# A change to a kernel

A Trainium2 kernel in Tile for eight cores. Each change is traced through the code before it is run; then its result is given, and at the end why.

## The inputs

From the reference program:

~~~python
D_MODEL = 2048
BATCH = 1
SEQ = 256
DEPTH = 2
CHUNK = 64
Q_BLOCK = 128
ROPE_THETA = 10000.0
EPS = 1e-6
NEG = -1e30
D_MIX = D_MODEL
D_FF = 4 * D_MODEL
A_HEADS = 4
A_DQK = D_MIX // 16
A_DV = 2 * A_DQK
A_WIDTH = A_HEADS * A_DV
B_GROUPS = 4
B_CH = D_MIX // 16
B_WIDTH = B_GROUPS * B_CH
B_BLOCK = 128
C_HEADS = 4
C_DH = D_MIX // 16
C_WIDTH = C_HEADS * C_DH
IDX_HEADS = 8
IDX_DH = D_MIX // 32
TOPK_MAX = 256
IN_SIZES = (
    A_HEADS * 2 * A_DQK,
    A_HEADS * 2 * A_DQK,
    A_HEADS * A_DV,
    B_WIDTH,
    B_WIDTH,
    C_WIDTH,
    C_WIDTH,
    C_WIDTH,
    IDX_HEADS * IDX_DH,
    IDX_DH,
    IDX_HEADS,
)
N_IN = sum(IN_SIZES)
kernel_name = "hybrid_diffattn_gmlp_dsa_trunk"
_drawn_inputs = setup_float32
def setup_float32(seed: int = 0) -> dict:
    key = jax.random.key(0)
    ks = jax.random.split(key, 17)
    def nrm(k, shape, s):
        return jax.random.normal(k, shape, jnp.float32) * s
    L = DEPTH
    return {
        "x": nrm(ks[0], (BATCH, SEQ, D_MODEL), 1.0),
        "c": nrm(ks[1], (BATCH, D_MODEL), 1.0),
        "w_mod": nrm(ks[2], (L, D_MODEL, 6 * D_MODEL), 0.5 * D_MODEL ** -0.5),
        "b_mod": nrm(ks[3], (L, 6 * D_MODEL), 0.01),
        "w_in": nrm(ks[4], (L, D_MODEL, N_IN), D_MODEL ** -0.5),
        "w_out": nrm(ks[5], (L, D_MIX, D_MODEL), D_MIX ** -0.5),
        "a_qnorm": 1.0 + nrm(ks[6], (L, A_DQK), 0.05),
        "a_knorm": 1.0 + nrm(ks[7], (L, A_DQK), 0.05),
        "a_lambda": nrm(ks[8], (L, 4, A_DQK), 0.1),
        "a_subln": 1.0 + nrm(ks[9], (L, A_DV), 0.05),
        "b_vnorm": 1.0 + nrm(ks[10], (L, B_WIDTH), 0.05),
        "b_ws": nrm(ks[11], (L, B_GROUPS, B_BLOCK, B_BLOCK), B_BLOCK ** -0.5),
        "b_bias": 1.0 + nrm(ks[12], (L, B_GROUPS, B_BLOCK), 0.1),
        "c_qnorm": 1.0 + nrm(ks[13], (L, C_DH), 0.05),
        "c_knorm": 1.0 + nrm(ks[14], (L, C_DH), 0.05),
        "w_ff1": nrm(ks[15], (L, D_MODEL, D_FF), D_MODEL ** -0.5),
        "w_ff2": nrm(ks[16], (L, D_FF, D_MODEL), D_FF ** -0.5),
    }
def setup_float32(seed=0):
    import zlib
    import numpy as np
    out = dict(_drawn_inputs(seed))
    spreads = {}
    factors = {'a_qnorm': 8.0,
     'a_knorm': 8.0,
     'a_subln': 4.952,
     'b_vnorm': 8.0,
     'b_bias': 3.747,
     'c_qnorm': 8.0,
     'c_knorm': 8.0}
    for name, (base, spread) in spreads.items():
        noise = np.random.default_rng([zlib.crc32(name.encode()), seed]).standard_normal(out[name].shape)
        drawn = base * np.exp(spread * noise) if base else spread * noise
        out[name] = __import__('jax').numpy.asarray(drawn.astype(out[name].dtype))
    for name, factor in factors.items():
        out[name] = (out[name] * factor).astype(out[name].dtype)
    return out
def setup_inputs():
    return {k: jnp.asarray(v).astype(jnp.bfloat16) for k, v in setup_float32(0).items()}
~~~

## The kernel

This version passes the check below. Parts that the changes do not touch are left out, as marked.

~~~python
import math
import numpy as np
import concourse.bass as bass
import concourse.tile as tile
from concourse import mybir
BF = mybir.dt.bfloat16
H = mybir.dt.float16
F = mybir.dt.float32
AF = mybir.ActivationFunctionType
ALU = mybir.AluOpType
AX = mybir.AxisListType
EPS = 1e-6
NEG = -1e30
G = [list(range(8))]
SC = 128 ** -0.5
DEPTH = 3
NOSYNC = mybir.DependencyInfo(mybir.DependencyClass.NoSync, mybir.DependencyReason.DATA)
SYNC = mybir.DependencyInfo(mybir.DependencyClass.Sync, mybir.DependencyReason.DATA)
def input_shard_spec():
    ax = ("core_a", "core_b", "hbm")
    return {
        "x": (None, None, ax),
        "w_out": (None, None, ax),
        "w_ff1": (None, None, ax),
        "w_ff2": (None, ax, None),
    }
def _rope_half(dim):
    inv = (1.0 / (np.float32(10000.0) ** (np.arange(0, dim, 2, dtype=np.float32) / np.float32(dim)))).astype(np.float32)
    ang = (np.arange(256, dtype=np.float32)[:, None] * inv[None, :]).astype(np.float32)
    return np.cos(ang).astype(np.float32), np.sin(ang).astype(np.float32)
def kernel(tc, ins, outs):
    nc = tc.nc
    V, S, P, T = nc.vector, nc.scalar, nc.gpsimd, nc.tensor
# ... lines 34 to 38 left out
    with tc.sbuf_pool(name="const", bufs=1) as cp, tc.sbuf_pool(name="wts", bufs=9) as wp, \
# ... lines 40 to 43 left out
        def mmt(name):
            return pmm.tile([128, 512], F, name=name, tag="mm")
        def smt(name, shape=(128, 512), dt=F):
            return psm.tile(list(shape), dt, name=name, tag="sm")
        c16 = cp.tile([16, 128], BF, name="c16")
        nc.sync.dma_start(out=c16[:], in_=ins["c"][0].rearrange("(k p) -> k p", p=128))
        xs = op.tile([128, 2, 256], BF, name="xs", tag="iT")
# ... lines 51 to 54 left out
        bm = cp.tile([12, 2, 128], BF, name="bm")
        bmv = ins["b_mod"].rearrange("l (i d) -> (l i) d", d=2048)
        chain = []
        fz = cp.tile([1, 2], BF, name="fz")
        def fence(t):
            nc.sync.dma_start(out=fz[:], in_=t[0:1, 0:2])
        def wload(out, in_, depth=DEPTH):
            i = nc.sync.dma_start(out=out, in_=in_)
            chain.append(i)
            if len(chain) > depth:
                tc.add_manual_dep(i.ins, chain[-1 - depth].ins.name, SYNC)
        def by_role(A, I0, I1, D):
            with tc.If(pid < 4) as c:
                A()
            with c.Else():
                with tc.If(pid < 6) as c2:
                    with tc.If(pid < 5) as c3:
                        I0()
                    with c3.Else():
                        I1()
                with c2.Else():
                    D()
        def load_mod(l, ch):
            t = mp.tile([128, 4096], BF, name=f"wm{l}_{ch}", tag="m")
            v = t[:].rearrange("p (k e) -> p k e", k=16)
            src = ins["w_mod"][l].rearrange("(k p) n -> p k n", p=128)
            for q in range(2):
                wload(v[:, q * 8:(q + 1) * 8, :], src[:, q * 8:(q + 1) * 8, bass.ds(psp * 256 + ch * 2048, 256)])
            return v
        def load_win(l):
            ts = [wp.tile([128, 4096], BF, name=f"wi{l}_{q}", tag="w") for q in range(4)]
# ... lines 86 to 88 left out
            for q in range(4):
                rows = src[:, q * 4:(q + 1) * 4, :]
                def ld(a, g, n, c0, stride, off):
                    v = rows[:, :, c0:c0 + g * stride].rearrange("p k (g n) -> p k g n", g=g)
                    nc.sync.dma_start(out=vs[q][:, :, a:a + g * n].rearrange("p k (g n) -> p k g n", g=g), in_=v[:, :, :, bass.ds(off, n)])
                if q >= 2:
                    fence(ts[q - 2])
                with tc.If(psp < 4) as c:
                    for z in range(2):
                        v = rows[:, 2 * z:2 * z + 2, 0:3072].rearrange("p k (g n) -> p k g n", g=3)
                        for kk in range(2):
                            nc.sync.dma_start(out=vs[q][:, 2 * z + kk, 0:768].rearrange("p (g n) -> p g n", g=3), in_=v[:, kk, :, bass.ds(hd * 256, 256)])
                with c.Else():
                    with tc.If(psp < 6) as c2:
                        nc.sync.dma_start(out=vs[q][:, :, 0:584], in_=rows[:, :, 5632:6216])
                        for i in range(2):
# ... lines 105 to 114 left out
        def load_wout(l):
            t = wop.tile([128, 4096], BF, name=f"wo{l}", tag="wo")
            v = t[:].rearrange("p (k e) -> p k e", k=16)
            src = ins["w_out"][l].rearrange("(k p) n -> p k n", p=128)
            for q in range(2):
                wload(v[:, q * 8:(q + 1) * 8, :], src[:, q * 8:(q + 1) * 8, :])
            return v
        def load_ff1(l):
            src = ins["w_ff1"][l].rearrange("(k p) n -> p k n", p=128)
            vs = []
            for q in range(4):
                t = wp.tile([128, 4096], BF, name=f"f1{l}_{q}", tag="w")
                v = t[:].rearrange("p (k e) -> p k e", k=8)
                for z in range(2):
                    k0 = (q % 2) * 8 + z * 4
                    wload(v[:, z * 4:(z + 1) * 4, :], src[:, k0:k0 + 4, (q // 2) * 512:(q // 2 + 1) * 512], 2 - l)
                vs.append(v)
            return vs
        def load_ff2(l):
            src = ins["w_ff2"][l].rearrange("(k p) n -> p k n", p=128)
            vs = []
            for q in range(4):
                t = wp.tile([128, 4096], BF, name=f"f2{l}_{q}", tag="w")
                v = t[:].rearrange("p (k e) -> p k e", k=8)
                for z in range(2):
                    wload(v[:, z * 4:(z + 1) * 4, :], src[:, z * 4:(z + 1) * 4, q * 512:(q + 1) * 512], 2 - l)
                vs.append(v)
            return vs
        def load_small():
            pb = lambda a: a[(slice(None),) * len(a.shape)].partition_broadcast(128)
            def A():
                nc.sync.dma_start(out=gq[:, 0, :, :], in_=pb(ins["a_qnorm"]))
                nc.sync.dma_start(out=gq[:, 1, :, :], in_=pb(ins["a_knorm"]))
                nc.sync.dma_start(out=sub[:], in_=pb(ins["a_subln"]))
                nc.sync.dma_start(out=alam[:], in_=pb(ins["a_lambda"]))
            def B():
                nc.sync.dma_start(out=vg[:], in_=pb(ins["b_vnorm"][:, bass.ds(hd * 128, 128)]))
                nc.sync.dma_start(out=bws[:], in_=ins["b_ws"][:, bass.ds(hd, 1)].rearrange("l o i j -> i (l o) j"))
                nc.sync.dma_start(out=bbi[:], in_=pb(ins["b_bias"][:, bass.ds(hd, 1), :].rearrange("l o i -> l (o i)")))
            def D():
                nc.sync.dma_start(out=gq[:, 0, :, :], in_=pb(ins["c_qnorm"]))
                nc.sync.dma_start(out=gq[:, 1, :, :], in_=pb(ins["c_knorm"]))
            with tc.If(psp < 4) as c:
                A()
            with c.Else():
                B()
                with tc.If(psp >= 6):
                    D()
        wm, win, wo, f1, f2 = {}, {}, {}, {}, {}
        ropef = cp.tile([128, 2, 192], F, name="ropef")
        gq = cp.tile([128, 2, 2, 128], BF, name="gq")
        sub = op.tile([128, 2, 256], BF, name="sub", tag="g2")
        alam = op.tile([128, 2, 4, 128], BF, name="alam", tag="g1")
        vg = cp.tile([128, 2, 128], BF, name="vg")
        bws = cp.tile([128, 2, 128], BF, name="bws")
        bbi = cp.tile([128, 2, 128], BF, name="bbi")
        wm[0, 0], wm[0, 1] = load_mod(0, 0), load_mod(0, 1)
        nc.sync.dma_start(out=bm[:], in_=bmv[:, bass.ds(psp * 256, 256)].rearrange("q (h p) -> q h p", p=128))
        nc.scalar.dma_start(out=ropef[:], in_=tab_d[:].rearrange("(b p) e -> p b e", p=128))
        win[0] = load_win(0)
        for ch in range(2, 4):
            wm[0, ch] = load_mod(0, ch)
        wo[0] = load_wout(0)
        for ch in range(4, 6):
            wm[0, ch] = load_mod(0, ch)
        f1[0] = load_ff1(0)
        f2[0] = load_ff2(0)
        pid = nc.partition_id()
        p4, p5 = (pid + 4) & 7, (pid + 3) & 7
        onesf = cp.tile([128, 128], F, name="onesf")
        V.memset(onesf[:], 1.0)
        idf = cp.tile([128, 128], F, name="idf")
        P.memset(idf[:], 0.0)
        P.affine_select(out=idf[:], in_=idf[:], compare_op=ALU.not_equal, fill=1.0, base=0, pattern=[[-1, 128]], channel_multiplier=1)
        idb = cp.tile([128, 128], BF, name="idb")
        V.tensor_copy(idb[:], idf[:])
        idh = cp.tile([128, 128], H, name="idh")
        V.tensor_copy(idh[:], idf[:])
        sel = cp.tile([128, 128], F, name="sel")
        V.memset(sel[:], 0.0)
        V.memset(sel[:].rearrange("p (a b) -> p a b", b=32)[:, :, 0:1], 1.0)
        mkl = cp.tile([128, 128], BF, name="mkl")
        V.memset(mkl[:], 0.0)
        V.memset(mkl[0:1, 0:64], 1.0)
        mkr = cp.tile([128, 128], BF, name="mkr")
        V.memset(mkr[:], 0.0)
        V.memset(mkr[0:1, 64:128], NEG)
        epsc = cp.tile([128, 2], F, name="epsc")
        V.memset(epsc[:, 0:1], EPS)
        V.memset(epsc[:, 1:2], -2.0 * 0.7978845608028654)
        cz = cp.tile([128, 16, 32], H, name="cz")
        V.memset(cz[:], 0.0)
        shz = cp.tile([128, 16, 32], H, name="shz")
        V.memset(shz[:], 0.0)
        onesh = cp.tile([128, 128], H, name="onesh")
        V.memset(onesh[:], 1.0)
        ikz = cp.tile([128, 4, 64], H, name="ikz")
        P.memset(ikz[:], 0.0)
        mmsg = [cp.tile([128, 386 - 2 * b], H, name=f"mmsg{b}") for b in range(2)]
        msk = [cp.tile([128, 128 * (b + 1)], BF, name=f"msk{b}") for b in range(2)]
        for b in range(2):
            P.memset(mmsg[b][:], 0.0)
            P.memset(msk[b][:], 0.0)
        cf = op.tile([16, 128], F, name="cf", tag="pe")
        V.tensor_copy(cf[:], c16[:])
        ce = op.tile([16, 128], F, name="ce", tag="on")
        V.tensor_scalar(ce[:], cf[:], -1.0, 80.0, op0=ALU.mult, op1=ALU.min)
        S.activation(ce[:], ce[:], AF.Exp)
        V.tensor_scalar_add(ce[:], ce[:], 1.0)
        V.reciprocal(ce[:], ce[:])
        V.tensor_tensor(cf[:], cf[:], ce[:], op=ALU.mult)
        ch2 = op.tile([16, 2, 128], H, name="ch2", tag="scr")
# ... lines 227 to 232 left out
        bmT = cp.tile([128, 12, 2], F, name="bmT")
# ... lines 234 to 237 left out
        xT = cp.tile([128, 2, 256], F, name="xT")
# ... lines 239 to 243 left out
        modc = [cp.tile([128, 6, 2], F, name=f"modc{l}") for l in range(2)]
        osc = [cp.tile([128, 2, 2], F, name=f"osc{l}") for l in range(2)]
        def mod_mm(l, pr, wv, tag="mev"):
            ps = mmt(f"pm{l}{pr}")
            for c in range(2):
                for kt in range(16):
                    j = kt % 4
                    T.matmul(ps[32 * j:32 * j + 32, c * 256:(c + 1) * 256], lhsT=cz[:, kt, :], rhs=wv[c][:, kt, :],
                             start=(kt < 4), stop=(kt >= 12), tile_position=(0, 32 * j))
            ev = op.tile([128, 512], F, name=f"mev{l}{pr}", tag=tag)
            S.copy(ev[:], ps[:])
            return ev
        def mod_fin(l, pr, ev):
            p2 = smt(f"pm2{l}{pr}", (128, 2, 2))
            for c in range(2):
                for h in range(2):
                    T.matmul(p2[:, c, h:h + 1], lhsT=ev[:, c * 256 + h * 128:c * 256 + (h + 1) * 128], rhs=onesf[:, 0:1],
                             start=True, stop=True)
            V.tensor_tensor(modc[l][:, 2 * pr:2 * pr + 2, :], p2[:], bmT[:, l * 6 + 2 * pr:l * 6 + 2 * pr + 2, :], op=ALU.add)
            if pr == 0:
                V.tensor_scalar_add(osc[l][:, 0, :], modc[l][:, 1, :], 1.0)
            if pr == 2:
                V.tensor_scalar_add(osc[l][:, 1, :], modc[l][:, 4, :], 1.0)
        def mod_pair(l, pr, wv):
            mod_fin(l, pr, mod_mm(l, pr, wv))
        sends = []
        def in_order():
            for i in reversed(nc.cur_bb.bb.instructions):
                if "HostgenTrigger" in type(i).__name__ and i.name not in sends:
                    if sends:
                        tc.add_manual_dep(i, sends[-1], NOSYNC)
                    sends.append(i.name)
                    return
            assert False
        def allgather(dst, src, st):
            with tc.collective(replica_groups=G, shared_outs=[dst], sems=1, stream=st) as cc:
                cc.remote_dma_broadcast_einops(dst, src, remote_sem=cc.sems[0], repeat="R p f -> S p R f")
                in_order()
                cc.wait_inc(cc.sems[0], 16, acquire=[dst])
        def alltoall(dst, src, st):
            with tc.collective(replica_groups=G, shared_outs=[dst], sems=1, stream=st) as cc:
                cc.remote_dma_broadcast_einops(dst, src, remote_sem=cc.sems[0], rearrange="R p S f -> S p R f")
                in_order()
                cc.wait_inc(cc.sems[0], 16, acquire=[dst])
        def y_msg(l, b, which, shl=None):
            base = 512 if which == 0 else 256
            W = base + 2 + (4 if shl is not None else 0)
            return ap.tile([128, W // 2], F, name=f"ym{l}{b}{which}", tag=f"ym{which}"), W, base
        def y_pre(l, b, which, shl=None, msg=None):
            mf, W, base = y_msg(l, b, which, shl) if msg is None else msg
            m = mf[:].bitcast(H)
            xb = xT[:, :, b * 128:(b + 1) * 128]
            sq = op.tile([128, 2, 128], F, name=f"sq{l}{b}{which}", tag="sq")
# ... lines 297 to 308 left out
        def y_ssq(l, b, which, pre):
            mf, sq, W, base = pre
            pq = smt(f"pq{l}{b}{which}", (128, 1))
            for j in range(2):
                T.matmul(pq[:], lhsT=sq[:, j, :], rhs=onesf[:, 0:1], start=(j == 0), stop=(j == 1))
            S.copy(mf[:, base // 2:base // 2 + 1], pq[:])
        def y_send(l, b, which, pre):
            mf, W, base = pre[0], pre[-2], pre[-1]
            y = ap.tile([128, 8, W // 2], F, name=f"yr{l}{b}{which}", tag="yr0" if which == 0 else "rcv")
            allgather(y[:], mf[:], b)
            return y, y[:].rearrange("p r w -> p (r w)").bitcast(H).rearrange("p (r w) -> p r w", r=8)
        def y_post(l, b, which, pre):
            y_ssq(l, b, which, pre)
            return y_send(l, b, which, pre)
        def norms(y, l, b, which):
            base = 512 if which == 0 else 256
            f = y[0]
            ss = ap.tile([128, 4], F, name=f"ss{l}{b}{which}", tag="ss")
            V.reduce_sum(ss[:, 0:1], f[:, :, base // 2:base // 2 + 1].rearrange("p r o -> p (r o)"), axis=AX.X)
            S.activation(ss[:, 0:1], ss[:, 0:1], AF.Ln, scale=1.0 / 2048, bias=epsc[:, 0:1])
            S.activation(ss[:, 1:2], ss[:, 0:1], AF.Exp, scale=-0.5)
            return ss
        def put_shift(view, base, n):
            for i in range(2):
                if i < n:
                    V.tensor_copy(shz[:, :, i:i + 1].rearrange("p (r j) o -> p r (j o)", j=2), view[:, :, base + 2 * i:base + 2 * i + 2])
                else:
                    V.memset(shz[:, :, i:i + 1], 0.0)
        def shift_mm(ps, off, n, wv):
            for kt in range(16):
                j = kt % 4
                T.matmul(ps[32 * j:32 * j + 32, off:off + n], lhsT=shz[:, kt, :], rhs=wv(kt),
                         start=(kt < 4), stop=(kt >= 12), tile_position=(0, 32 * j))
        def shift_steps(l, ranges, out):
# ... lines 343 to 350 left out
            for ps, (a, e) in zip(pss, ranges):
                n = e - a
                sv = op.tile([128, 2, 512], H, name=f"sv{l}{a}", tag=f"sev{a > 0}")
# ... lines 354 to 356 left out
        def shift_in_b(l, parts):
            for a, e, sv in parts:
                n = e - a
                pb = mmt(f"pshb{l}{a}")
                for i in range(2):
                    T.matmul(pb[:, 0:n], lhsT=onesh[:], rhs=sv[:, i, 0:n], start=(i == 0), stop=(i == 1))
                S.copy(shb[:, a:e], pb[:, 0:n])
        def touch(pss):
            for ps in pss:
                T.matmul(ps[:, 0:1], lhsT=idh[:], rhs=idh[:, 0:1], start=True, stop=True)
        def adv(g, n):
            for _ in range(n):
                next(g, None)
        def shift_ff(l, bk):
            ev = op.tile([128, 1024], H, name=f"sff{l}", tag="sevFalse")
            for g in range(2):
                ps = bk[1 + g]
                shift_mm(ps, 0, 512, lambda kt: f1[l][2 * g + kt // 8][:, kt % 8, :])
                S.copy(ev[:, g * 512:(g + 1) * 512], ps[:])
            for g in range(2):
                ps = bk[3 - 2 * g]
                T.matmul(ps[:], lhsT=onesh[:], rhs=ev[:, g * 512:(g + 1) * 512], start=True, stop=True)
                S.copy(shb[:, g * 512:(g + 1) * 512], ps[:])
        def proj_steps(l, b, groups, pss):
            for kt in range(16):
                R, j = kt // 2, kt % 2
                w = win[l][kt // 4][:, kt % 4, :]
                hi = y1[b][1][:, R, j * 128:(j + 1) * 128]
                lo = y1[b][1][:, R, 256 + j * 128:256 + (j + 1) * 128]
                for ps, (a, e, k) in zip(pss, groups):
                    if kt == 0:
                        T.matmul(ps[:, 0:e - a], lhsT=hi, rhs=w[:, a:e], start=True, stop=False)
                for ps, (a, e, k) in zip(pss, groups):
                    if k:
                        T.matmul(ps[:, 0:k], lhsT=lo, rhs=w[:, a:a + k], start=False, stop=False)
                for ps, (a, e, k) in zip(pss, groups):
                    if kt > 0:
                        T.matmul(ps[:, 0:e - a], lhsT=hi, rhs=w[:, a:e], start=False, stop=(kt == 15))
                yield
        def banks(l, b):
            return [mmt(f"pp{l}{b}{i}") for i in range(2)]
        def proj(l, b, groups):
            pss = banks(l, b)
            for _ in proj_steps(l, b, groups, pss):
                pass
            return pss
        def evac(l, b, groups, pss):
            for ps, (a, e, k) in zip(pss, groups):
                V.scalar_tensor_tensor(Pt[b][:, a:e], ps[:, 0:e - a], rr[b][:, 1:2], shb[:, a:e], op0=ALU.mult, op1=ALU.add)
        cg = [cp.tile([128, 2, 2, 128], F, name="cg")] * 2
        sg = [cp.tile([128, 2, 2, 128], F, name="sg")] * 2
        c64 = cp.tile([128, 2, 64], F, name="c64")
        s64 = cp.tile([128, 2, 64], F, name="s64")
        nlam = [cp.tile([128, 1], F, name=f"nlam{l}") for l in range(2)]
        subg = [cp.tile([128, 256], F, name=f"subg{l}") for l in range(2)]
        wsT = [cp.tile([128, 128], H, name=f"wsT{l}") for l in range(2)]
        def tables(l):
            for b in range(2):
                cs, sn = ropef[:, b, 0:64], ropef[:, b, 64:128]
                g = gq[:, :, l, :]
                V.tensor_tensor(cg[l][:, b, :, :].rearrange("p q (h d) -> p q h d", h=2), cs.unsqueeze(1).unsqueeze(1).to_broadcast([128, 2, 2, 64]),
                                g.rearrange("p q (h d) -> p q h d", h=2), op=ALU.mult)
                snb = sn.unsqueeze(1).to_broadcast([128, 2, 64])
                V.tensor_tensor(sg[l][:, b, :, 64:128], snb, g[:, :, 0:64], op=ALU.mult)
                V.scalar_tensor_tensor(sg[l][:, b, :, 0:64], snb, -1.0, g[:, :, 64:128], op0=ALU.mult, op1=ALU.mult)
        def idx_tables():
            for b in range(2):
                for h in range(2):
                    V.tensor_copy(c64[:, b, h * 32:(h + 1) * 32], ropef[:, b, 128:160])
                V.tensor_copy(s64[:, b, 32:64], ropef[:, b, 160:192])
                V.tensor_scalar_mul(s64[:, b, 0:32], ropef[:, b, 160:192], -1.0)
        def prep_A(l):
            li = 0.8 - 0.6 * math.exp(-0.3 * l)
            pr = op.tile([128, 2, 128], F, name=f"lp{l}", tag="scr2")
            V.tensor_tensor(pr[:, 0, :], alam[:, l, 0, :], alam[:, l, 1, :], op=ALU.mult)
            V.tensor_tensor(pr[:, 1, :], alam[:, l, 2, :], alam[:, l, 3, :], op=ALU.mult)
            ls = op.tile([128, 2], F, name=f"ls{l}", tag="ls")
            V.reduce_sum(ls[:], pr[:], axis=AX.X)
            S.activation(ls[:], ls[:], AF.Exp)
            V.tensor_tensor(nlam[l][:], ls[:, 1:2], ls[:, 0:1], op=ALU.subtract)
            V.tensor_scalar_add(nlam[l][:], nlam[l][:], -li)
            V.tensor_scalar_mul(subg[l][:], sub[:, l, :], 1.0 - li)
        def prep_B(l):
            V.memset(bws[0:64, l, 64:128], 0.0)
            pw = smt(f"pw{l}", (128, 128), BF)
            T.transpose(pw[:], bws[:, l, :], idb[:])
            V.tensor_copy(wsT[l][:], pw[:])
        KT = [cp.tile([128, 2, 256], H, name="KT")] * 2
        VV = [cp.tile([128, 2, 256], H, name="VV")] * 2
        IKT = [cp.tile([128, 2, 256], H, name="IKT")] * 2
        QTC = [cp.tile([128, 2, 128], H, name=f"QTC{b}") for b in range(2)]
        Pt = [cp.tile([128, 1024], F, name=f"Pt{b}") for b in range(2)]
        shb = cp.tile([128, 1024], F, name="shb")
        acc = [cp.tile([128, 128 * (b + 1)], F, name=f"acc{b}") for b in range(2)]
        def rope_norm(Pt, c0, nq, l, b, nm, ilv=iter(())):
            n = 2 * nq
            src = Pt[:, c0:c0 + n * 128].rearrange("p (q m d) -> p q m d", q=2, m=nq)
            ssq = op.tile([128, n], F, name=f"rs{nm}", tag="rs")
            next(ilv, None)
            scr = op.tile([128, 128], F, name=f"scr{nm}", tag="scr")
            for i in range(n):
                S.activation(scr[:], Pt[:, c0 + i * 128:c0 + (i + 1) * 128], AF.Square, accum_out=ssq[:, i:i + 1])
            S.activation(ssq[:], ssq[:], AF.Ln, scale=1.0 / 128, bias=epsc[:, 0:1])
            S.activation(ssq[:], ssq[:], AF.Exp, scale=-0.5)
            t1 = op.tile([128, 2, nq, 128], F, name=f"t1{nm}", tag="rt1")
            t2 = op.tile([128, 2, nq, 128], F, name=f"t2{nm}", tag="rt2")
            cgb = cg[l][:, b, :, :].unsqueeze(2).to_broadcast([128, 2, nq, 128])
            V.tensor_tensor(t1[:], src, cgb, op=ALU.mult)
            adv(ilv, 2)
            for h in range(2):
# ... lines 467 to 470 left out
            o = op.tile([128, n, 128], H, name=f"qk{nm}", tag="qk")
            V.tensor_tensor(o[:], t1[:].rearrange("p q m d -> p (q m) d"), ssq[:].unsqueeze(2).to_broadcast([128, n, 128]), op=ALU.mult)
            return o
        def heads_A(l, b, fill=lambda n: None):
            qk = rope_norm(Pt[b], 0, 2, l, b, f"A{l}{b}")
            V.tensor_copy(VV[l][:, b, :], Pt[b][:, 512:768])
            fill(6)
            pt = smt(f"ptA{l}{b}", (128, 4, 128), H)
            for i in range(4):
                T.transpose(pt[:, i, :], qk[:, i, :], idh[:])
            S.copy(QTC[b][:], pt[:, 0:2, :])
            V.tensor_copy(KT[l][:, :, b * 128:(b + 1) * 128], pt[:, 2:4, :])
        def mixers_A(l, b, fill=lambda n: None, extra=lambda: None):
            nk = 128 * (b + 1)
            QT = QTC[b]
# ... lines 486 to 489 left out
            mx = op.tile([128, 2], F, name=f"mx{l}{b}", tag="mx")
            V.reduce_max(mx[:], ps[:, :, 0:nk], axis=AX.X)
            V.tensor_scalar_mul(mx[:], mx[:], -SC)
            pe = op.tile([128, 2, 256], H, name=f"pe{l}{b}", tag="pe")
            sm = op.tile([128, 2], F, name=f"sm{l}{b}", tag="smx")
# ... lines 495 to 499 left out
            aw = op.tile([128, 256], H, name=f"aw{l}{b}", tag="aw")
# ... lines 501 to 506 left out
            aT = op.tile([128, 2, 128], H, name=f"aT{l}{b}", tag="aT")
# ... lines 508 to 511 left out
            scr = op.tile([128, 256], F, name=f"scrA{l}{b}", tag="scr2")
            so = op.tile([128, 1], F, name=f"so{l}{b}", tag="so")
# ... lines 514 to 516 left out
            on = op.tile([128, 256], H, name=f"on{l}{b}", tag="on")
# ... lines 518 to 523 left out
        def prep_C(l, b, ilv, fill=lambda n: None):
            qk = rope_norm(Pt[b], 0, 2, l, b, f"C{l}{b}", ilv)
            S.copy(VV[l][:, b, :], Pt[b][:, 512:768])
            fill(3)
            pt = smt(f"ptC{l}{b}", (128, 4, 128), H)
            for i in range(4):
                T.transpose(pt[:, i, :], qk[:, i, :], idh[:])
            adv(ilv, 1)
            S.copy(QTC[b][:], pt[:, 0:2, :])
            V.tensor_copy(KT[l][:, :, b * 128:(b + 1) * 128], pt[:, 2:4, :])
            adv(ilv, 1)
        def attn_C(l, b, bias):
            nk = 128 * (b + 1)
            ps = smt(f"psC{l}{b}", (128, 2, 256))
            for m in range(2):
                T.matmul(ps[:, m, 0:nk], lhsT=QTC[b][:, m, :], rhs=KT[l][:, m, 0:nk], start=True, stop=False)
                T.matmul(ps[:, m, 0:nk], lhsT=idb[:], rhs=bias, start=False, stop=True)
            mx = op.tile([128, 2], F, name=f"mxc{l}{b}", tag="mx")
            V.reduce_max(mx[:], ps[:, :, 0:nk], axis=AX.X)
            V.tensor_scalar_mul(mx[:], mx[:], -SC)
            pe = IKT[l]
            sm = op.tile([128, 2], F, name=f"smc{l}{b}", tag="smx")
            for m in range(2):
                S.activation(pe[:, m, 0:nk], ps[:, m, 0:nk], AF.Exp, scale=SC, bias=mx[:, m:m + 1], accum_out=sm[:, m:m + 1])
            for m in range(2):
                V.reciprocal(sm[:, m:m + 1], sm[:, m:m + 1])
                V.tensor_scalar_mul(pe[:, m, 0:nk], pe[:, m, 0:nk], sm[:, m:m + 1])
        def attn_C2(l, b):
            pe = IKT[l]
            pa = smt(f"paC{l}{b}", (128, 2, 2, 128), H)
            for m in range(2):
                for k in range(b + 1):
                    T.transpose(pa[:, m, k, :], pe[:, m, k * 128:(k + 1) * 128], idh[:])
            aT = op.tile([128, 2, 2, 128], H, name=f"aTc{l}{b}", tag="aT")
            V.tensor_copy(aT[:, 0, 0:b + 1, :], pa[:, 0, 0:b + 1, :])
            S.copy(aT[:, 1, 0:b + 1, :], pa[:, 1, 0:b + 1, :])
            po = smt(f"poC{l}{b}", (128, 2, 128))
            for m in range(2):
                for k in range(b + 1):
                    T.matmul(po[:, m, :], lhsT=VV[l][:, k, m * 128:(m + 1) * 128], rhs=aT[:, m, k, :], start=(k == 0), stop=(k == b))
            V.tensor_copy(mmsg[b][:, 0:256], po[:].rearrange("p m t -> p (m t)"))
        def rope64(l, b, c0, n, nm):
            src = Pt[b][:, c0:c0 + n * 64].rearrange("p (h d) -> p h d", d=64)
            t1 = op.tile([128, 9, 64], F, name=f"it1{nm}", tag="rt1")
            t2 = op.tile([128, 9, 64], F, name=f"it2{nm}", tag="rt2")
            iq = op.tile([128, 9, 2, 64], H, name=f"iq{nm}", tag="iq")
            parts = [(0, n)] if n == 1 else [(4, n), (0, 4)]
            for u, v in parts:
                w = v - u
                V.tensor_tensor(t1[:, u:v, :], src[:, u:v, :], c64[:, b, :].unsqueeze(1).to_broadcast([128, w, 64]), op=ALU.mult)
                for h in range(2):
                    V.tensor_tensor(t2[:, u:v, h * 32:(h + 1) * 32], src[:, u:v, (1 - h) * 32:(2 - h) * 32],
                                    s64[:, b, h * 32:(h + 1) * 32].unsqueeze(1).to_broadcast([128, w, 32]), op=ALU.mult)
                V.tensor_tensor(t1[:, u:v, :], t1[:, u:v, :], t2[:, u:v, :], op=ALU.add)
                S.copy(iq[:, u:v, 0, :], t1[:, u:v, :])
            for u, v in parts:
                V.tensor_tensor(iq[:, u:v, 1, :], t1[:, u:v, :], iq[:, u:v, 0, :], op=ALU.subtract)
            return iq
        def put_ik(l, b, iq, i):
            V.tensor_copy(ikz[:, 0, :], iq[:, i, 0, :])
            V.tensor_copy(ikz[:, 1, :], iq[:, i, 0, :])
            V.tensor_copy(ikz[:, 2, :], iq[:, i, 1, :])
            pk = smt(f"pk{l}{b}", (128, 2, 128), H)
            for h in range(2):
                T.transpose(pk[:, h, :], ikz[:, 2 * h:2 * h + 2, :].rearrange("p a d -> p (a d)"), idh[:])
            S.copy(IKT[l][:, :, b * 128:(b + 1) * 128], pk[:])
        def scores(l, b):
            nk = 128 * (b + 1)
            iq = rope64(l, b, 0, 9, f"{l}{b}")
            put_ik(l, b, iq, 8)
            yield
            iT = op.tile([128, 8, 128], H, name=f"iT{l}{b}", tag="iT")
            for g in (1, 0):
                pi = smt(f"pi{l}{b}{g}", (128, 4, 128), H)
                for h in range(4):
                    T.transpose(pi[:, h, :], iq[:, 4 * g + h, :, :].rearrange("p a d -> p (a d)"), idh[:])
                (S.copy if g else V.tensor_copy)(iT[:, 4 * g:4 * g + 4, :], pi[:])
            ac = acc[b]
            yield
            for g in range(4):
                ps = smt(f"pis{l}{b}{g}", (128, 2, 256))
                for i in range(2):
                    h = 2 * g + i
                    T.matmul(ps[:, i, 0:nk], lhsT=iT[:, h, :], rhs=IKT[l][:, 0, 0:nk], start=True, stop=False)
                    T.matmul(ps[:, i, 0:nk], lhsT=iT[:, h, :], rhs=IKT[l][:, 1, 0:nk], start=False, stop=True)
                R = ap.tile([128, 2, 256], F, name=f"R{l}{b}{g}", tag="R")
                S.activation(R[:, :, 0:nk], ps[:, :, 0:nk], AF.Relu)
                for i in range(2):
                    h = 2 * g + i
                    w = Pt[b][:, 576 + h:577 + h]
                    if h == 0:
                        V.tensor_scalar_mul(ac[:], R[:, 0, 0:nk], w)
                    else:
                        V.scalar_tensor_tensor(ac[:], R[:, i, 0:nk], w, ac[:], op0=ALU.mult, op1=ALU.add)
                yield
            V.memset(ac[0:64, nk - 64:nk], NEG)
        def topk(l, b, lo, hi):
            ac = acc[b]
            for r in range(lo, hi):
                m8 = op.tile([128, 8], F, name=f"m8{l}{b}{r}", tag="m8")
                V.max(m8[:], ac[:])
                V.match_replace(ac[:], m8[:], ac[:], -3.0e38)
            if hi == 8:
                V.tensor_scalar(msk[b][:], ac[:], -2.0e38, NEG, op0=ALU.is_gt, op1=ALU.mult)
        def mix_B_steps(l, b, c0, slot, keep=None):
            U = Pt[b][:, c0:c0 + 256]
            g1 = op.tile([128, 256], F, name=f"g1{l}{b}", tag="gB1")
            g2 = op.tile([128, 256], F, name=f"g2{l}{b}", tag="gB2")
            k0 = 2.0 * 0.7978845608028654
            S.activation(g1[:], U, AF.Square)
            S.activation(g1[:], g1[:], AF.Identity, scale=-k0 * 0.044715, bias=epsc[:, 1:2])
            yield
            V.tensor_tensor(g1[:], g1[:], U, op=ALU.mult)
            V.tensor_scalar_min(g1[:], g1[:], 80.0)
            yield
            S.activation(g1[:], g1[:], AF.Exp)
            S.activation(g1[:], g1[:], AF.Ln, bias=onesf[:, 0:1])
            S.activation(g1[:], g1[:], AF.Exp, scale=-1.0)
            yield
            V.tensor_tensor(g2[:], g1[:], U, op=ALU.mult)
            yield
            sv = op.tile([128, 1], F, name=f"sv{l}{b}", tag="sv")
            scr = op.tile([128, 128], F, name=f"scB{l}{b}", tag="scrB")
            S.activation(scr[:], g2[:, 128:256], AF.Square, accum_out=sv[:])
            S.activation(sv[:], sv[:], AF.Ln, scale=1.0 / 128, bias=epsc[:, 0:1])
            S.activation(sv[:], sv[:], AF.Exp, scale=-0.5)
            vn = op.tile([128, 2, 128], H, name=f"vn{l}{b}", tag="vn") if keep is None else keep
            S.copy(vn[:, 1, :], g2[:, 0:128])
            yield
            V.scalar_tensor_tensor(vn[:, 0, :], g2[:, 128:256], sv[:, 0:1], vg[:, l, :], op0=ALU.mult, op1=ALU.mult)
            if keep is None:
                yield from mix_B_end(l, b, slot, vn)
        def mix_B_end(l, b, slot, vn):
            pz = smt(f"pz{l}{b}", (128, 128))
            pu = smt(f"pu{l}{b}", (128, 128), H)
            T.matmul(pz[:], lhsT=vn[:, 0, :], rhs=wsT[l][:], start=True, stop=True)
            T.transpose(pu[:], vn[:, 1, :], idh[:])
            yield
            zz = op.tile([128, 128], F, name=f"zz{l}{b}", tag="zz")
            V.tensor_tensor(zz[:], pz[:], bbi[:, l, :], op=ALU.add)
            V.tensor_tensor(mmsg[b][:, slot * 128:(slot + 1) * 128], zz[:], pu[:], op=ALU.mult)
        def mix_B(l, b, c0, slot):
            for _ in mix_B_steps(l, b, c0, slot):
                pass
        QA, VA = (0, 512, 512), (512, 768, 0)
        IQ, IKB, BB = (0, 512, 512), (512, 840, 72), (584, 840, 0)
        CQ, CVB = (0, 512, 0), (512, 1024, 0)
        order = [(h, j, 2 * h + j) for h in range(4) for j in range(2)] + \
                [(4 + g, 0 if g < 2 else 2, 8 + g) for g in range(4)] + [(6 + h // 2, h % 2, 12 + h) for h in range(4)]
        def bcast_mask(l, b):
            mk = ap.tile([128, 8, 128 * (b + 1)], BF, name=f"mk{l}{b}", tag="rcv")
            allgather(mk[:], msk[b][:], b)
            return mk[:, 4 + b, :]
        def bcast_mix(l, b):
            W = 386 - 2 * b
            mr = ap.tile([128, 8, W], H, name=f"mr{l}{b}", tag="yr0")
            allgather(mr[:], mmsg[b][:], b)
            return mr
        def out_mm(l, b, mr):
            pw = mmt(f"pwo{l}{b}")
            for j in range(2):
                for i, (R, s, kt) in enumerate(order):
                    T.matmul(pw[:, j * 128:(j + 1) * 128], lhsT=wo[l][:, kt, j * 128:(j + 1) * 128],
                             rhs=mr[:, R, s * 128:(s + 1) * 128], start=(i == 0), stop=(i == 15))
            return pw
        def out_upd(l, b, pw):
            for j in range(2):
                xb = xT[:, j, b * 128:(b + 1) * 128]
                V.scalar_tensor_tensor(xb, pw[:, j * 128:(j + 1) * 128], modc[l][:, 2, j:j + 1], xb, op0=ALU.mult, op1=ALU.add)
            return y_pre(l, b, 1)
        def ff_in_mm(l, b, ps, g, kt):
            R, j = kt // 2, kt % 2
            T.matmul(ps[:], lhsT=y2[b][1][:, R, j * 128:(j + 1) * 128], rhs=f1[l][2 * g + kt // 8][:, kt % 8, :],
                     start=(kt == 0), stop=(kt == 15))
        def ff_in(l, b, early=None):
            nn = norms(y2[b], l, b, 1)
            ff = ap.tile([128, 8, 128], BF, name=f"ff{l}{b}", tag="ff")
            ft = op.tile([128, 1024], BF, name=f"ft{l}{b}", tag="sevFalse")
            def turn(g):
                pt = smt(f"pft{l}{b}{g}", (128, 4, 128), BF)
                for i in range(4):
                    T.transpose(pt[:, i, :], ft[:, g * 512 + i * 128:g * 512 + (i + 1) * 128], idb[:])
                (V.tensor_copy if g else S.copy)(ff[:, 4 * g:4 * g + 4, :], pt[:])
            for g in range(2):
                ps, k0 = early[g] if early else (mmt(f"pf{l}{b}{g}"), 0)
                for kt in range(k0, 16):
                    ff_in_mm(l, b, ps, g, kt)
                    if g == 1 and kt == 11:
                        turn(0)
                        yield ff
                h = op.tile([128, 512], F, name=f"h{l}{b}{g}", tag="mev")
                for z in range(2):
                    c = slice(z * 256, (z + 1) * 256)
                    o = slice(g * 512 + z * 256, g * 512 + (z + 1) * 256)
                    V.scalar_tensor_tensor(h[:, c], ps[:, c], nn[:, 1:2], shb[:, o], op0=ALU.mult, op1=ALU.add)
                    V.scalar_tensor_tensor(ft[:, o], h[:, c], 0.0, h[:, c], op0=ALU.max, op1=ALU.mult)
                yield ff
            turn(1)
            yield ff
        def ff_out_mm(l, ff, ps, g, lo, hi):
            for ft in range(lo, hi):
                T.matmul(ps[:], lhsT=ff[:, ft, :], rhs=f2[l][g][:, ft, :], start=(ft == 0), stop=(ft == 7))
        def ff_out_ev(snd, ps, g):
            (S.copy if g % 2 else V.tensor_copy)(snd[:, 2 * g:2 * g + 2, :], ps[:])
        def ff_out(l, b, ff, snd, g):
            ps = mmt(f"pg{l}{b}{g}")
            ff_out_mm(l, ff, ps, g, 0, 8)
            ff_out_ev(snd, ps, g)
        def ff_out2(l, b, ff, snd, turn):
            pss = [mmt(f"pg{l}{b}{g}") for g in range(2)]
            for g in range(2):
                ff_out_mm(l, ff, pss[g], g, 0, 4)
            next(turn)
            for g in range(2):
                ff_out_mm(l, ff, pss[g], g, 4, 8)
                ff_out_ev(snd, pss[g], g)
        def ff_send(l, b, snd):
            rv = ap.tile([128, 8, 256], BF, name=f"rcv{l}{b}", tag="rcv")
            alltoall(rv[:], snd[:], b)
            return rv
        def new_snd(l, b):
            return op.tile([128, 8, 256], BF, name=f"snd{l}{b}", tag="snd")
        def ff_sum(l, b, rv):
            ps = mmt(f"pr{l}{b}")
            for j in range(2):
                for R in range(8):
                    T.matmul(ps[:, j * 128:(j + 1) * 128], lhsT=rv[:, R, j * 128:(j + 1) * 128], rhs=idb[:], start=(R == 0), stop=(R == 7))
            for j in range(2):
                xb = xT[:, j, b * 128:(b + 1) * 128]
                V.scalar_tensor_tensor(xb, ps[:, j * 128:(j + 1) * 128], modc[l][:, 5, j:j + 1], xb, op0=ALU.mult, op1=ALU.add)
        mod_pair(0, 0, [wm[0, 0], wm[0, 1]])
        pre = [y_pre(0, b, 0, 0) for b in range(2)]
        y1 = [y_post(0, b, 0, pre[b]) for b in range(2)]
        rr = [None, None]
        for l in range(2):
            rr[0] = norms(y1[0], l, 0, 0)
            put_shift(y1[0][1], 514, 2)
            bk = banks(l, 0)
            touch(bk)
            roles = [([QA, VA], bk, [(0, 512), (512, 768)]), ([IQ, IKB], bk, [(0, 512), (512, 840)]),
                     ([IKB], bk[1:], [(0, 512), (512, 840)]), ([CQ, CVB], bk, [(0, 512), (512, 1024)])]
            pg = [proj_steps(l, 0, gr, b_) for gr, b_, sh in roles]
            def part(n):
                by_role(*[(lambda g=g: adv(g, n)) for g in pg])
            def last_part(i):
                gr, b_, sh = roles[i]
                if l == 0:
                    [lambda: (tables(0), prep_A(0), prep_A(1)), idx_tables, idx_tables, lambda: tables(0)][i]()
                parts = []
                if l == 0:
                    ss = shift_steps(l, sh, parts)
                    for q in range(4):
                        adv(pg[i], 3)
                        next(ss)
                    next(ss, None)
                    if i:
                        prep_B(0)
                        prep_B(1)
                    adv(pg[i], 4)
                    shift_in_b(l, parts)
                else:
                    adv(pg[i], 16)
                evac(l, 0, gr, b_)
            def first_part(i):
                parts = []
                for _ in shift_steps(l, roles[i][2], parts):
                    pass
                adv(pg[i], 6)
                shift_in_b(l, parts)
            if l == 1:
                by_role(*[(lambda i=i: first_part(i)) for i in range(4)])
                ff_sum(0, 1, rv1)
                pre = y_pre(1, 1, 0)
                part(3)
                y1[1] = y_post(1, 1, 0, pre)
            by_role(*[(lambda i=i: last_part(i)) for i in range(4)])
            touch(bk)
            def mods():
                mod_fin(l, 1, mev)
                V.tensor_copy(mmsg[0][:, 384:386], modc[l][:, 3, :])
            mev = mod_mm(l, 1, [wm[l, 2], wm[l, 3]])
            with tc.If(p4 < 1):
                sc, ib = scores(l, 0), mix_B_steps(l, 0, 584, 0)
                if l == 1:
                    next(ib)
                    next(sc)
                    next(ib)
                    adv(sc, 2)
                    next(ib)
                    adv(sc, 1)
                    next(ib)
                    adv(sc, 1)
                    next(ib)
                adv(sc, 9)
                topk(l, 0, 0, 1)
                if l == 1:
                    next(ib)
                topk(l, 0, 1, 3)
                if l == 1:
                    next(ib, None)
                topk(l, 0, 3, 5)
                mods()
                topk(l, 0, 5, 8)
            mk0 = bcast_mask(l, 0)
            rr[1] = norms(y1[1], l, 1, 0)
            nxt = banks(l, 1)
            touch(nxt)
            grp = [[QA, VA], [IQ, IKB], [CQ, CVB], [BB]]
            gs = [proj_steps(l, 1, gr, nxt) for gr in grp]
            with tc.If(pid < 4):
                adv(gs[0], 2)
                heads_A(l, 0, lambda n: adv(gs[0], 2))
                mixers_A(l, 0, lambda n: adv(gs[0], n), mods)
                adv(gs[0], 99)
                evac(l, 1, grp[0], nxt)
            with tc.If(p4 < 1):
                if l == 0:
                    mix_B(l, 0, 584, 0)
                adv(gs[3], 16)
            with tc.If(pid >= 6):
                adv(gs[2], 5)
                prep_C(l, 0, mix_B_steps(l, 0, 768, 2), lambda n: adv(gs[2], n))
                mods()
                adv(gs[2], 16)
                evac(l, 1, grp[2], nxt)
                prep_C(l, 1, iter(()))
                attn_C(l, 0, mk0)
                attn_C2(l, 0)
            with tc.If(p5 < 1):
                adv(gs[1], 3)
                put_ik(l, 0, rope64(l, 0, 512, 1, f"k{l}"), 0)
                mods()
                ib = mix_B_steps(l, 0, 584, 0)
                adv(ib, 5)
                adv(gs[1], 16)
                adv(ib, 3)
                evac(l, 1, grp[1], nxt)
            mr0 = bcast_mix(l, 0)
            mev2 = mod_mm(l, 2, [wm[l, 4], wm[l, 5]], "snd")
            with tc.If(p4 < 1):
                evac(l, 1, [BB], nxt)
            with tc.If(pid < 4):
                heads_A(l, 1)
            with tc.If(p5 < 1):
                for _ in scores(l, 1):
                    pass
                topk(l, 1, 0, 3)
            mod_fin(l, 2, mev2)
            with tc.If(pid >= 6):
                for _ in mix_B_steps(l, 1, 768, 2, QTC[0]):
                    pass
            pw = out_mm(l, 0, mr0)
            pre = out_upd(l, 0, pw)
            put_shift(mr0[:], 384, 1)
            y2 = [y_post(l, 0, 1, pre)]
            with tc.If(p5 < 1):
                topk(l, 1, 3, 8)
            mk1 = bcast_mask(l, 1)
            touch(nxt)
            fb = [mmt(f"pf{l}0{i}") for i in range(4)]
            touch(fb)
            def front():
                shift_ff(l, fb)
                for kt in range(16):
                    ff_in_mm(l, 0, fb[0], 0, kt)
            with tc.If(pid < 4) as c:
                mixers_A(l, 1, extra=front)
            with c.Else():
                front()
            with tc.If(p4 < 2):
                for _ in mix_B_steps(l, 1, 584, 0, QTC[1]):
                    pass
            for kt in range(8):
                ff_in_mm(l, 0, fb[2], 1, kt)
            fi = ff_in(l, 0, [(fb[0], 16), (fb[2], 8)])
            next(fi)
            with tc.If(pid >= 6):
                attn_C(l, 1, mk1)
                for _ in mix_B_end(l, 1, 2, QTC[0]):
                    pass
            with tc.If(p4 < 2):
                for _ in mix_B_end(l, 1, 0, QTC[1]):
                    pass
            next(fi)
            with tc.If(pid >= 6):
                attn_C2(l, 1)
            ff0 = next(fi)
            mr1 = bcast_mix(l, 1)
            snd = new_snd(l, 0)
            ff_out2(l, 0, ff0, snd, fi)
            if l == 0:
                for ch in range(4):
                    wm[1, ch] = load_mod(1, ch)
                win[1] = load_win(1)
                wo[1] = load_wout(1)
                f1[1] = load_ff1(1)
                for ch in range(4, 6):
                    wm[1, ch] = load_mod(1, ch)
                f2[1] = load_ff2(1)
            pw = out_mm(l, 1, mr1)
            pre = out_upd(l, 1, pw)
            if l == 0:
                mev = mod_mm(1, 0, [wm[1, 0], wm[1, 1]])
            y2.append(y_post(l, 1, 1, pre))
            ff_out(l, 0, ff0, snd, 2)
            if l == 0:
                mod_fin(1, 0, mev)
            ff_out(l, 0, ff0, snd, 3)
            rv0 = ff_send(l, 0, snd)
            if l == 0:
                with tc.If(pid < 4):
                    tables(1)
                with tc.If(pid >= 6):
                    tables(1)
            fi = ff_in(l, 1)
            adv(fi, 2)
            ff1_ = next(fi)
            ff_sum(l, 0, rv0)
            def finish(b):
                pf = smt(f"pfin{b}", (128, 2, 128))
                for j in range(2):
                    T.transpose(pf[:, j, :], xT[:, j, b * 128:(b + 1) * 128], idf[:])
                fo = ap.tile([128, 256], BF, name=f"fo{b}", tag="fo")
                V.tensor_copy(fo[:], pf[:].rearrange("p j d -> p (j d)"))
                fr = ap.tile([128, 8, 256], BF, name=f"fr{b}", tag="rcv")
                allgather(fr[:], fo[:], b)
                nc.sync.dma_start(out=outs[0][0][b * 128:(b + 1) * 128, :], in_=fr[:].rearrange("p r d -> p (r d)"))
            snd = new_snd(l, 1)
            if l == 0:
                pre = y_pre(1, 0, 0, 1)
            ff_out2(l, 1, ff1_, snd, fi)
            if l == 0:
                y1 = [y_post(1, 0, 0, pre), None]
            if l == 1:
                finish(0)
            ff_out(l, 1, ff1_, snd, 2)
# ... lines 960 to 965 left out
~~~

## The check

Each version is built for the chip and then run in the instruction-level simulator with its race detector on. The run must end, and the outputs must be finite and agree with the reference within bounds. A version can fail by a data race, a semaphore race, a deadlock, NaN or inf, wrong values, a read of memory that it has not written, or a refusal by the build. The simulator fills memory that was never written with NaN and refuses most reads of bytes that still belong to an earlier tile. Tile gives a tile its slot at its first write; tiles of one tag take their slots in the order in which the code first writes them, while other ready work may be reordered; a deadlock over slots is found when the kernel is built.

## Change 1, to the kernel above

~~~diff
--- before.py
+++ after.py
@@ -168,6 +168,7 @@
         vg = cp.tile([128, 2, 128], BF, name="vg")
         bws = cp.tile([128, 2, 128], BF, name="bws")
         bbi = cp.tile([128, 2, 128], BF, name="bbi")
+        P.memset(bbi[:], 0.0)
         wm[0, 0], wm[0, 1] = load_mod(0, 0), load_mod(0, 1)
         nc.sync.dma_start(out=bm[:], in_=bmv[:, bass.ds(psp * 256, 256)].rearrange("q (h p) -> q h p", p=128))
         nc.scalar.dma_start(out=ropef[:], in_=tab_d[:].rearrange("(b p) e -> p b e", p=128))
@@ -410,6 +411,8 @@
         nlam = [cp.tile([128, 1], F, name=f"nlam{l}") for l in range(2)]
         subg = [cp.tile([128, 256], F, name=f"subg{l}") for l in range(2)]
         wsT = [cp.tile([128, 128], H, name=f"wsT{l}") for l in range(2)]
+        for w in wsT:
+            P.memset(w[:], 0.0)
         def tables(l):
             for b in range(2):
                 cs, sn = ropef[:, b, 0:64], ropef[:, b, 64:128]
@@ -669,7 +672,7 @@
         IQ, IKB, BB = (0, 512, 512), (512, 840, 72), (584, 840, 0)
         CQ, CVB = (0, 512, 0), (512, 1024, 0)
         order = [(h, j, 2 * h + j) for h in range(4) for j in range(2)] + \
-                [(4 + g, 0 if g < 2 else 2, 8 + g) for g in range(4)] + [(6 + h // 2, h % 2, 12 + h) for h in range(4)]
+                [(4 + g, 2, 8 + g) for g in range(4)] + [(6 + h // 2, h % 2, 12 + h) for h in range(4)]
         def bcast_mask(l, b):
             mk = ap.tile([128, 8, 128 * (b + 1)], BF, name=f"mk{l}{b}", tag="rcv")
             allgather(mk[:], msk[b][:], b)
@@ -803,7 +806,7 @@
                 V.tensor_copy(mmsg[0][:, 384:386], modc[l][:, 3, :])
             mev = mod_mm(l, 1, [wm[l, 2], wm[l, 3]])
             with tc.If(p4 < 1):
-                sc, ib = scores(l, 0), mix_B_steps(l, 0, 584, 0)
+                sc, ib = scores(l, 0), mix_B_steps(l, 0, 584, 2)
                 if l == 1:
                     next(ib)
                     next(sc)
@@ -838,7 +841,7 @@
                 evac(l, 1, grp[0], nxt)
             with tc.If(p4 < 1):
                 if l == 0:
-                    mix_B(l, 0, 584, 0)
+                    mix_B(l, 0, 584, 2)
                 adv(gs[3], 16)
             with tc.If(pid >= 6):
                 adv(gs[2], 5)
@@ -853,7 +856,7 @@
                 adv(gs[1], 3)
                 put_ik(l, 0, rope64(l, 0, 512, 1, f"k{l}"), 0)
                 mods()
-                ib = mix_B_steps(l, 0, 584, 0)
+                ib = mix_B_steps(l, 0, 584, 2)
                 adv(ib, 5)
                 adv(gs[1], 16)
                 adv(ib, 3)
@@ -891,7 +894,7 @@
             with c.Else():
                 front()
             with tc.If(p4 < 2):
-                for _ in mix_B_steps(l, 1, 584, 0, QTC[1]):
+                for _ in mix_B_steps(l, 1, 584, 2, QTC[0]):
                     pass
             for kt in range(8):
                 ff_in_mm(l, 0, fb[2], 1, kt)
@@ -899,11 +902,8 @@
             next(fi)
             with tc.If(pid >= 6):
                 attn_C(l, 1, mk1)
-                for _ in mix_B_end(l, 1, 2, QTC[0]):
-                    pass
-            with tc.If(p4 < 2):
-                for _ in mix_B_end(l, 1, 0, QTC[1]):
-                    pass
+            for _ in mix_B_end(l, 1, 2, QTC[0]):
+                pass
             next(fi)
             with tc.If(pid >= 6):
                 attn_C2(l, 1)
~~~

### Trace

1. The hunks in order.
 - Hunk 1: new `P.memset(bbi[:], 0.0)`, on a const tile [128,2,128] BF.
 - Hunk 2: `P.memset(w[:], 0.0)` over both `wsT` tiles, [128,128] H.
 - Hunk 3: `order` reads slot 2 of `mr` for R 4 to 7; before it was slot 0 for R 4 and 5.
 - Hunks 4, 5, 6: block 0 on cores 4 and 5 passes slot 2 instead of 0 (`mmsg[0]`).
 - Hunk 7: block 1 on cores 4 and 5 keeps `vn` in `QTC[0]` instead of `QTC[1]`.
 - Hunk 8: `mix_B_end(l, 1, 2, QTC[0])` leaves both Ifs and runs once on all eight cores. It touches the tags sm (`pz`, `pu`) and zz, and `mmsg[1]` columns 256:384.

2. Hunk 1: can the memset wipe the loaded bias? `B()` in `load_small` does `nc.sync.dma_start(out=bbi[:], ...)`. The call itself is in a left-out line. Since `bbi` is created on the line just above the memset, any call that uses it is traced after the memset. Tile records write after write, so the DMA waits for Pool. The memset has no input and waits on nothing, so the SP queue cannot be held in a cycle. The DMA covers all of `bbi` on cores 4 to 7, and cores 0 to 3 keep 0.0. The operand is SBUF and the engine is Pool, which is legal because only PSUM is closed to it.

3. Hunk 2: order against `prep_B`. `V.tensor_copy(wsT[l][:], pw[:])` is called in `last_part` under `if l == 0` and `if i:`, so for roles 1, 2 and 3, that is cores 4 to 7, after the memset in the trace. It writes the full [128,128]. Cores 0 to 3 never run it, so both of their `wsT` tiles stay zero. The loop name `w` is local in every printed function that uses it (`proj_steps`, `scores`, `rope64`), so nothing is captured by accident.

4. Hunk 3: which message columns are read? g=0 gives (4, 2, 8), g=1 gives (5, 2, 9), g=2 gives (6, 2, 10) and g=3 gives (7, 2, 11). The read is `mr[:, R, s * 128:(s + 1) * 128]`, columns 256:384. `W = 386 - 2 * b` is 386 for b=0 and 384 for b=1, so 384 is within both. The kt values 8 to 11 are as before, so the weights still match the groups.

5. Hunks 4 to 6: is every producer of block 0 moved?
 - Core 4 (`p4 = (pid + 4) & 7` is 0): at l=0 `ib` is created and never advanced, and `mix_B(l, 0, 584, 2)` does the work. At l=1 the `ib` with slot 2 is advanced by `next(ib)` and finished at `next(ib, None)`.
 - Steps at l=1: the yields of `mix_B_steps` are five, then one in `mix_B_end`. Five `next` calls come before `adv(sc, 9)`. The sixth, before `topk(l, 0, 1, 3)`, runs `vn[:, 0, :]`, `pz` and `pu` up to the yield. The seventh writes `mmsg[0][:, 256:384]`.
 - Core 5: `adv(ib, 5)` and `adv(ib, 3)` reach the end too.
 - Cores 6 and 7 already pass slot 2 with `768, 2`.
 All four producers now match `order`.

6. Does slot 2 of `mmsg[0]` collide with other columns? `mods` writes `mmsg[0][:, 384:386]`, and slot 2 ends at 384. `attn_C2` writes 0:256. Slot 0 on cores 4 and 5 keeps the zeros of `P.memset(mmsg[b][:], 0.0)`; it is sent but no entry of `order` reads it. No never-written bytes enter the broadcast.

7. Hunk 7: is `QTC[0]` free on cores 4 and 5? Its printed writers are `heads_A` (If `pid < 4`), `prep_C` (If `pid >= 6`) and `mix_B_steps` at l, 1. Its readers are `mixers_A` and `attn_C`, under the same two conditions, and `mix_B_end`. Cores 4 and 5 have no other use. The shape [128,2,128] H is that of `vn`. `S.copy(vn[:, 1, :], ...)` and the `V.scalar_tensor_tensor` on `vn[:, 0, :]` fill both halves before the end call.

8. Hunk 8 on cores 6 and 7: does something overwrite `QTC[0]` between `mix_B_steps(l, 1, 768, 2, QTC[0])` and the end? `attn_C(l, 1, mk1)` reads `QTC[1]`. The If `p4 < 2` writes `QTC[0]`, but pid 6 has p4 = 2 and pid 7 has 3, so the body is skipped. The contents stay right. Earlier, `attn_C(l, 0, mk0)` read `QTC[0]` in an If traced before the overwrite, and Tile orders that write after read.

9. Hunk 8 on cores 0 to 3: are the bytes written and finite?
 - `QTC[0]`: `heads_A(l, 0)` does `S.copy(QTC[b][:], pt[:, 0:2, :])`, the full tile, in both layers. Those are normalised q values, finite in fp16.
 - `wsT[l]`: zero by hunk 2. `bbi[:, l, :]`: zero by hunk 1. `idh`: set on every core.
 - So `pz` = 0, `zz` = 0 + 0, and `mmsg[1][:, 256:384]` = 0 times a finite `pu` = 0. `order` takes R 0 to 3 only at j = 0 and 1, so slot 2 of those cores is not read at all.
 `vg` is not used in `mix_B_end`, so its absence there does not matter.

10. Would the slot-2 write hurt `mixers_A(l, 1)`? Part of that function is left out. `order` takes its results from slots 0 and 1, columns 0:256, so a write to 256:384 after it cannot change what is read. Its read of `QTC[1]` is not touched now or before.

11. Is the read outside an If ordered with writers inside several Ifs? On core 0 the PE has already read `QTC[0]` in block 0's `mixers_A`, so the ScalarE copy is behind it. On cores 6 and 7 the last writer in the trace is the skipped `p4 < 2` body, while the real one is the `pid >= 6` body. Tile schedules an If as one unit and its dependency history holds both writers; the waits have to hold for either path. `mmsg[0]` shows the same need: its columns are written in several Ifs and then read by an unconditional broadcast. The Trainium skill does not say how waits around a skipped body are placed, so this is the least closed point, with no printed line against it.

12. PSUM: `pz` and `pu` are both in tag sm and live together. That pair already existed, and the change removes one pair. `ff_in`'s first `next` only evacuates `fb[0]`, whose tag is mm. The open accumulation in `fb[2]` (kt 0 to 7) is in another tile and so another bank; the PSUM page states that a start clears bits of the whole bank only, so `pz`'s `start=True` does not reach it. Next in sm comes `pft` from `turn(0)`, which, if it needs one of their slots, gets it after `zz` and the product have read `pz` and `pu`. Those reads need only `bbi` and `zz`, never `pft`, so no cycle over slots.

13. Operand legality: `V.tensor_tensor(zz[:], pz[:], bbi[:, l, :])` has one PSUM input, and so does the product with `pu`. The PSUM page warns against two PSUM inputs; neither has two. The transpose writes fp16 from fp16 as before, in 128 contiguous, even columns.

14. Removed block: the `p4 < 2` If around `mix_B_end` goes with its slot-0 write. `bcast_mix(l, 1)` is traced after the unconditional write to `mmsg[1]` and after `attn_C2`, and the send depends on both. On cores 4 and 5 the new call takes `QTC[0]`, their own `wsT`, and `bbi` with the right bias, so the result is the old one in slot 2.

15. Weighing: no fault is found. The riskiest new access is the unconditional read of `QTC[0]`, `wsT` and `bbi` on cores 0 to 3. It closes by `S.copy(QTC[b][:], pt[:, 0:2, :])` and the two memsets. What remains open is the wait handling of step 11. The forecast is a pass.

Verdict before the run: it passes the check (chance of passing: 90 in 100).

### Result

The version passed the check.

## Why change 1 passed

A near version read memory that it had not written, or went out of bounds:

~~~text
concourse.bass_interp.WorkerFailure: Worker process crashed during simulation: 1 (exit code 1), 2 (exit code 1), 3 (exit code 1), 4 (exit code 1)
Worker 1 raised RuntimeError: Attempt to read data for sbuf tensor wsT0_342 (id: 69) accessed memory that's uninitialized
(The other workers' errors are in this exception's `raised`, and on stderr.)
~~~

From that version to this one:

~~~diff
--- before.py
+++ after.py
@@ -169,4 +169,5 @@
         bws = cp.tile([128, 2, 128], BF, name="bws")
         bbi = cp.tile([128, 2, 128], BF, name="bbi")
+        P.memset(bbi[:], 0.0)
         wm[0, 0], wm[0, 1] = load_mod(0, 0), load_mod(0, 1)
         nc.sync.dma_start(out=bm[:], in_=bmv[:, bass.ds(psp * 256, 256)].rearrange("q (h p) -> q h p", p=128))
@@ -411,4 +412,6 @@
         subg = [cp.tile([128, 256], F, name=f"subg{l}") for l in range(2)]
         wsT = [cp.tile([128, 128], H, name=f"wsT{l}") for l in range(2)]
+        for w in wsT:
+            P.memset(w[:], 0.0)
         def tables(l):
             for b in range(2):
~~~

The riskiest edit takes `for _ in mix_B_end(l, 1, 2, QTC[0])` out of its Ifs, so all eight cores run it. By role, cores 0 to 3 never call `prep_B`, the only other writer of `wsT`. By its `psp` test, `load_small` gives them no `bbi` either. The new `P.memset(w[:], 0.0)` and `P.memset(bbi[:], 0.0)` write those bytes before the loads, the transposes and the first read.

`QTC[0]` is already filled there: `heads_A(l, 0)` copies the whole tile. The product is therefore zero times a finite transpose. It lands in columns 256:384 of `mmsg[1]`, while `order` reads only slots 0 and 1 from ranks 0 to 3.

The near version differs only in lacking the two memsets. Four workers, numbered 1 to 4, crashed; the one error printed, that of worker 1, calls `wsT0_342` "uninitialized". The four are likely cores 0 to 3 counted from one, since core 4 does run `prep_B`. The only printed read of the tile is `rhs=wsT[l][:]` in `mix_B_end`. `bbi` would likely have been the next such read; no run of a version with only the `wsT` memset is shown.

The deciding rule, that never-written memory may as a rule not be read, comes from the check's description and the message.

The trace in hindsight. The forecast was right. Step 9 decided it: it asked who writes `QTC[0]`, `wsT` and `bbi` on cores 0 to 3, and found the copy and the two memsets. Step 2 rests on the left-out call of `load_small` and on the left-out definition of `psp`. Step 10 leans on unseen lines of `mixers_A`, and the finite q values of step 9 on partly left-out `rope_norm`. The pass settles step 11's doubt for the simulator: the waits around skipped If bodies held in this run. It settles nothing about the chip.

To carry over. When a block is moved out of a role-conditioned If so that every core runs it, list each operand and find its writer on the cores that used to skip it, even if their result is never used.
